# A change to a kernel

A Trainium2 kernel in raw Bass. Each change is traced through the code before it is run; then its result is given, and at the end why.

## The inputs

From the reference program:

~~~python
D_MODEL = 1024
BATCH = 1
SEQ = 512
DEPTH = 2
CHUNK = 64
Q_BLOCK = 128
EPS = 1e-6
MLA_HEADS = 6
MLA_Q_RANK = 256
MLA_KV_RANK = 128
MLA_NOPE = 64
MLA_ROPE = 32
MLA_V = 64
ROPE_THETA = 10000.0
DIFF_HEADS = 6
DIFF_QK = 32
DIFF_V = 2 * DIFF_QK
CH_HEADS = 4
CH_HD = 64
CH_LEFT = 8
CH_BAND = (CH_LEFT + 1) * CHUNK
REL_MAX = 256
N_REL = REL_MAX + CHUNK
MLA_WIDTH = MLA_HEADS * MLA_V
DIFF_WIDTH = DIFF_HEADS * DIFF_V
CH_WIDTH = CH_HEADS * CH_HD
MIX_WIDTH = MLA_WIDTH + DIFF_WIDTH + CH_WIDTH
IN_MLA = MLA_Q_RANK + MLA_KV_RANK + MLA_ROPE
IN_DIFF = 2 * DIFF_HEADS * 2 * DIFF_QK + DIFF_HEADS * DIFF_V
IN_CH = 3 * CH_WIDTH
IN_WIDTH = IN_MLA + IN_DIFF + IN_CH
D_FF = 2816
CONV_W = 3
DEPTH_2 = 1
N_HEADS_ATTN = 8
HEAD_DIM = 64
D_ATTN = N_HEADS_ATTN * HEAD_DIM
D_SSM = D_MODEL // 2
SSM_GROUP = 16
N_SSM_GROUPS = D_SSM // SSM_GROUP
SSM_STATE = 64
DT_MIN = 1e-3
DT_MAX = 1e-1
N_EXPERT_GROUPS = 4
EXPERTS_PER_GROUP = 8
TOP_K = 2
D_EXPERT = D_MODEL // 4
def setup_inputs(seed=0):
    out = dict(first_inputs(seed))
    for name, value in second_inputs(seed + 1).items():
        if name != "x":
            out[name + "_2"] = value
    return out
def setup_inputs(seed=0):
    import zlib
    import numpy as np
    out = dict(_drawn_inputs(seed))
    spreads = {}
    factors = {'mla_q_norm': 3.001,
     'mla_kv_norm': 2.957,
     'diff_norm': 3.172,
     'mla_out_norm': 2.887,
     'chunk_out_norm': 4.49,
     'norm_mix_g_2': 2.827,
     'q_norm_g_2': 7.855,
     'k_norm_g_2': 5.667,
     'ssm_A_re_2': 64.0,
     'ssm_B_im_2': 2.765,
     'ssm_C_re_2': 2.673,
     'b_router_group_2': 29.057,
     'b_router_expert_2': 8.0,
     'ssm_C_im_2': 2.835,
     'norm_ffn_g_2': 3.905}
    for name, (base, spread) in spreads.items():
        noise = np.random.default_rng([zlib.crc32(name.encode()), seed]).standard_normal(out[name].shape)
        drawn = base * np.exp(spread * noise) if base else spread * noise
        out[name] = __import__('jax').numpy.asarray(drawn.astype(out[name].dtype))
    for name, factor in factors.items():
        out[name] = (out[name] * factor).astype(out[name].dtype)
    return out
~~~

## The kernel

This version passes the check below. Parts that the changes do not touch are left out, as marked.

~~~python
import math
from contextlib import ExitStack
import concourse.bass as bass
from concourse import mybir
F32 = mybir.dt.float32
F32R = mybir.dt.float32r
I32 = mybir.dt.int32
ALU = mybir.AluOpType
ACT = mybir.ActivationFunctionType
AX_X = mybir.AxisListType.X
P = 128
T = 512
# ... lines 13 to 24 left out
CH_SCALE = CH_HD ** -0.5
# ... lines 26 to 65 left out
for _name, _n in (("ident", P), ("ones", P), ("block64", P), ("inv_freq", 1), ("phase", 1), ("sign", 1), ("eps", 1),
# ... lines 67 to 103 left out
assert 13 + 2 * SMALL.index(("uq", MLA_H - 1)) < FIRST_MLA - 4 and TOKEN_BLOCKS * NQ < 13
# ... lines 105 to 168 left out
SSM = D // 2
# ... lines 170 to 172 left out
YT = SSM // P
# ... lines 174 to 190 left out
for _name, _n in (("mix_norm", KD), ("ffn_norm", KD), ("q_gain", 1), ("k_gain", 1), ("b_forget", 1), ("d_skip", YT),
                  ("a_re", ST), ("a_im", ST), ("log_dt", ST), ("w_f", KD * FH), ("w_router", KD * NR), ("b_router", NR),
                  ("causal", P), ("before", P), ("place", 2 * NQ), ("base", NE), ("falling", NE), ("index", P), ("partition", 1), ("spare", 1), ("more_at", LISTS)):
# ... lines 194 to 197 left out
MID_TILES = [("u", 2), ("u", 3)] + [("g", n) for n in range(YT * 2)] + [("v", b, c) for b in range(2) for c in range(2)]
MID_TILES += [("g", n) for n in range(YT * 2, YT * 4)]
# ... lines 200 to 227 left out
def second_outputs():
# ... lines 229 to 236 left out
    for t in range(8):
# ... lines 238 to 240 left out
        elif t >= 2:
            out.append(("qk_sum", t - 2))
    out += [("qk_sum", 6), ("glu", 0), ("qk_sum", 7)]
    out += [("glu", m) for m in range(1, YT)] + [("pssm", m) for m in range(KD)]
# ... lines 245 to 255 left out
def last_use2(n):
# ... lines 257 to 260 left out
    if n < B2_PSSM:
        return "glu", YT - 1
# ... lines 263 to 277 left out
def build(nc, a, out):
    with ExitStack() as ctx:
# ... lines 280 to 381 left out
        us = part(YT * T).rearrange("p (c t) -> p c t", c=YT)
        ys = part(YT * T).rearrange("p (c t) -> p c t", c=YT)
# ... lines 384 to 389 left out
        y5 = [rstd[:, 0, :], rt_tiles[1]]
# ... lines 391 to 394 left out
        us_high = us_split.rearrange("p (k t) -> p k t", k=YT)
        ptb = [extra[:, 4 * n * T:4 * (n + 1) * T].rearrange("p (c t) -> p c t", c=NQ) for n in range(2)] + [us, ys]
# ... lines 397 to 405 left out
        part2 = [h_flat[:, 0:SLOT], ys.rearrange("p c t -> p (c t)"), h_flat[:, SLOT:2 * SLOT], extra[:, 0:SLOT]]
# ... lines 407 to 427 left out
        bmat = extra[:, 16 * T:18 * T].rearrange("p (a c n) -> p a c n", a=YT, c=2)
# ... lines 429 to 448 left out
        def c(name, n=None):
            lo, hi = CON[name]
            return con[:, lo:hi] if n is None else con[:, lo + n:lo + n + 1]
# ... lines 452 to 543 left out
        y_step = sem("y_step")
# ... lines 545 to 594 left out
        def _(sp):
# ... lines 596 to 654 left out
            sources.update({("g", 2 * n + 1): a["w2_g"][n] for n in range(2 * YT)})
# ... lines 656 to 670 left out
            def load_expert(e):
# ... lines 672 to 674 left out
                elif slot == EXPERT_SLOTS:
# ... lines 676 to 721 left out
        def _(pe):
# ... lines 723 to 729 left out
            def norm_sum(i, dst, *name, part=0):
                acc, pair = square_tiles(i, part)
                pe.wait_ge(summed, sums_at(i, KD - 2, part))
                pe.matmul(dst[:], c("ones"), acc, start=True, stop=False)
                pe.wait_ge(squares, squares_at(i, KD - 1, part))
                finish(pe.matmul(dst[:], c("ones"), pair[(KD - 1) % 2], start=False, stop=True), *name)
            pe.sem_inc(pe_done, PER_LAYER)
            pe.wait_ge(con_in, 16)
            for l in range(LAYERS):
                if l:
                    norm_sum(l * 2, bank[7], "norm", 0)
                else:
                    for k in range(KD):
                        pe.wait_ge(squares, squares_at(0, k))
                        ins = pe.matmul(bank[7][:], c("ones"), h[:, k, :], start=k == 0, stop=k == KD - 1)
# ... lines 745 to 788 left out
                for k in range(2):
                    ins = pe.matmul(bank[4][:], c("ones"), sq3[:, k, :], start=k == 0, stop=k == 1)
# ... lines 791 to 793 left out
                finish(pe.matmul(bank[3][:], c("ones"), sq3[:, 2, :], start=True, stop=True), "sum_kv", 0)
# ... lines 795 to 810 left out
                def up_tile(name, n):
# ... lines 812 to 819 left out
                    elif name == "uk":
# ... lines 821 to 831 left out
                for name in attention_order():
                    step, n = name[0], name[1]
                    if step == "scores":
# ... lines 835 to 839 left out
                        elif n == 0:
# ... lines 841 to 847 left out
                        elif kind == "diff":
# ... lines 849 to 856 left out
                    elif step == "token":
                        token_tile(*name[1:])
                    elif step in ("uq", "uk", "uv"):
                        up_tile(*name)
                    elif step == "turn":
# ... lines 862 to 888 left out
                for n, (lo, hi) in enumerate(OUT_NORM_TILES):
                    for k in range(lo, hi):
                        pe.wait_ge(out_squares, l * KD + (TILE_OF_PAIR.index(k) + 1))
                        ins = pe.matmul(bank[n][:], c("block64") if hi == lo + 1 else c("ones"), osq[:, k, :],
# ... lines 893 to 929 left out
                def ffn_out(m, lo, hi):
# ... lines 931 to 943 left out
                    elif hi == JF:
# ... lines 945 to 978 left out
            def mid_tile(i):
# ... lines 980 to 986 left out
                elif i < FIRST_QK + 2:
                    pe.wait_ge(g_out, i - 3)
                elif i >= FIRST_QK + 4:
# ... lines 990 to 1006 left out
            def state_outputs(pair):
                a_ = pair // 4
                pe.wait_ge(rotated, pair + 2)
                if pair % 4 == 0 and a_ >= 2:
                    pe.wait_ge(y_step, YSTEPS * (a_ - 2) + 1)
                for n in range(4):
                    for st in (pair, pair + 1):
                        r = st % 4 * SPC
                        ins = pe.matmul(bank[2 + a_ % 2][r:r + SPC, :], cmat[min(n, 2)][:, st, :], cs[st % 2][:, n, :],
# ... lines 1016 to 1041 left out
            for t in range(8):
# ... lines 1043 to 1053 left out
                elif t >= 2:
# ... lines 1055 to 1057 left out
            for m in range(YT):
                if m == 0:
                    pe.wait_ge(gelued, YT)
# ... lines 1061 to 1063 left out
                for k in range(YT):
                    ins = pe.matmul(bank[m if m < 2 else 4 + m][:], w[:, (m * YT + k) * P:(m * YT + k + 1) * P],
                                    ys[:, k, :], start=k == 0, stop=k == YT - 1)
# ... lines 1067 to 1072 left out
            for m in range(KD):
# ... lines 1074 to 1077 left out
                for k in range(YT):
                    if m == 0:
                        pe.wait_ge(h_split, SSM_SPLIT + k + 1)
                    ins = three2(bank[m % 2][:], n, slice((m % 4 * YT + k) * P, (m % 4 * YT + k + 1) * P),
                                 h_low[:, 4 + k, :], us_high[:, k, :], k == 0, k == YT - 1)
                finish(ins, "pssm", m)
            for name in attention2_order():
                step, n = name[0], name[1]
                if step == "scores2":
# ... lines 1087 to 1091 left out
                    elif n == 0:
# ... lines 1093 to 1098 left out
                elif step == "turn2":
# ... lines 1100 to 1155 left out
            for tc in range(NQ):
                dst, tok = bank[2][:, tc * NQ:(tc + 1) * NQ], slice(tc * P, (tc + 1) * P)
                pe.matmul(dst, acc[:, tok], c("ones")[:, 0:NQ], start=True, stop=False)
                ins = pe.matmul(dst, last_squares[(KD - 1) % 2][:, tok], c("ones")[:, 0:NQ], start=False, stop=True)
# ... lines 1160 to 1168 left out
            for j in range(NQ):
                ins = pe.matmul(bank[0][:, 0:NE], c("ones"), rt[:, 4, j, :], start=j == 0, stop=j == NQ - 1)
            finish(ins, "count", 0)
            for tc in range(NQ):
                for j in range(tc + 1):
                    ins = pe.matmul(bank[1][:, tc * NE:(tc + 1) * NE], c("ones") if j < tc else c2("before"), rt[:, 4, j, :],
# ... lines 1175 to 1267 left out
            for tc in range(NQ):
                for hf in range(2):
                    if tc == NQ - 1:
                        pe.wait_ge(y_evac, more * 2 + 2 * STEPS)
                    elif tc == 1:
                        pe.wait_ge(hidden, more + STEPS)
                    elif tc == 2:
# ... lines 1275 to 1279 left out
        def _(pool):
# ... lines 1281 to 1364 left out
            pool.wait_ge(gelued, YT)
# ... lines 1366 to 1417 left out
        def _(act):
            def root(i):
                act.activation(rstd[:, 0, :], bank[7][:], ACT.Ln, scale=1.0 / D, bias=c("eps")).then_inc(logs, 1)
                act.wait_ge(logs, i + 1)
                act.activation(rstd[:, 1, :], rstd[:, 0, :], ACT.Exp, scale=-0.5).then_inc(rstd_ready, 1)
            def square(i, k, part=0):
# ... lines 1424 to 1426 left out
                act.activation(pair[k % 2] if k else acc, x[:, k, :], ACT.Square, scale=c("final_norm", k) if part else 1.0)\
# ... lines 1428 to 1430 left out
            for k in range(KD):
                act.wait_ge(x_in[k * X_PARTS // KD], 16)
                act.activation(h[:, k, :], x[:, k, :], ACT.Square).then_inc(squares, 1)
            for l in range(LAYERS):
# ... lines 1435 to 1450 left out
                for t in range(14):
# ... lines 1452 to 1462 left out
                    elif t == 3:
# ... lines 1464 to 1466 left out
                        for k in range(3):
                            act.activation(sq3[:, k, :], cqkv[:, k, :], ACT.Square).then_inc(mla_squares, 1)
                    else:
                        scale = 1.0 if 7 <= t < 10 or t >= 12 else (c("diff_q", t - 4) if t < 7 else CH_SCALE)
                        dst = {4: 0, 5: 1, 6: 2, 7: 3, 8: 4, 9: 5, 10: 6, 11: 7, 12: 8, 13: 9}[t]
                        act.activation(qk[:, dst, :], bank[t % 4][:], ACT.Copy, scale=scale).then_inc(feature_out, 1)
                    if t % 2 and t < 13:
                        split_high((t + 3) // 2, (t + 3) // 2 % 2)
                def mla_roots():
                    act.wait_ge(pe_done, done(l, "sum_q", 0))
                    act.activation(tmp[2][:], bank[4][:], ACT.Ln, scale=1.0 / Q_RANK, bias=c("eps")).then_inc(mla_logs, 1)
                    act.wait_ge(pe_done, done(l, "sum_kv", 0))
                    act.activation(tmp[3][:], bank[3][:], ACT.Ln, scale=1.0 / KV_RANK, bias=c("eps")).then_inc(mla_logs, 1)
                    act.wait_ge(mla_logs, l * 2 + 2)
                    act.activation(tmp[2][:], tmp[2][:], ACT.Exp, scale=-0.5).then_inc(mla_rstd, 1)
                    act.activation(tmp[3][:], tmp[3][:], ACT.Exp, scale=-0.5).then_inc(mla_rstd, 1)
                def up_copy(name, n):
                    act.wait_ge(pe_done, done(l, name, n))
                    if name == "uq":
                        act.activation(qm[0:NOPE, n, :], bank[6][0:NOPE, :], ACT.Copy, scale=MLA_SCALE).then_inc(uq_out, 1)
# ... lines 1487 to 1502 left out
                for u, (kind, hd, m, i) in enumerate(MAPS):
# ... lines 1504 to 1508 left out
                    act.activation(probs[u % PBUF][:, 0:nk], probs[u % PBUF][:, 0:nk], ACT.Exp, bias=stat[:, 0, u:u + 1],
                                   scale=-1.0, accum_out=rsum[:, u:u + 1]).then_inc(exped, 1)
# ... lines 1511 to 1514 left out
                    elif t == 2:
                        mla_roots()
                    elif t == 5:
# ... lines 1518 to 1525 left out
                for n, k in enumerate(TILE_OF_PAIR):
# ... lines 1527 to 1529 left out
                    act.activation(osq[:, k, :], h[:, k, :], ACT.Square).then_inc(out_squares, 1)
                split_high(BLOCKS_PROJ, 0)
                for n, (lo, hi) in enumerate(OUT_NORM_TILES):
                    act.wait_ge(pe_done, done(l, "out_norm", n))
                    width = 64 if hi == lo + 1 else (hi - lo) * P
                    act.activation(orst[n][:], bank[n][:], ACT.Ln, scale=1.0 / width, bias=c("eps")).then_inc(out_logs, 1)
                for n in range(5):
                    act.wait_ge(out_logs, l * 5 + (n + 1))
                    act.activation(orst[n][:], orst[n][:], ACT.Exp, scale=-0.5).then_inc(out_rstd, 1)
# ... lines 1539 to 1551 left out
                def conv_tap(j, par_, ready, free):
                    for s in range(2):
                        act.wait_ge(pe_done, ready + s)
                        if free is not None:
                            act.wait_ge(ffn_act, free)
                        act.activation(conv[2 * par_ + s], bank[2 * par_ + s][:], ACT.Identity,
                                       scale=conv_g(2, s, j), bias=conv_g(3, s, j)).then_inc(conv_base, 1)
                def silu(par_, ready):
                    act.wait_ge(conv_done, ready)
                    act.activation(sil[par_], conv[2 * par_ + 1], ACT.Silu).then_inc(silued, 1)
                def conv_g(tap, s, j):
                    lo = PAR["conv_w"][0] + tap * 2 * JF + s * JF
                    if isinstance(j, int):
                        return par[:, lo + j:lo + j + 1]
                    return par[:, bass.ds(j + lo, 1)]
                split_high(SPLIT_FFN + 1, 1)
                for p, k in enumerate(TILE_ORDER[2]):
                    act.wait_ge(h_lowered, l * (3 * KD) + (2 * KD + p + 1))
                    act.activation(h_high[:, k, :], h_part[:, k, :], ACT.Copy).then_inc(h_split, 1)
                for j in range(2):
                    conv_tap(j, j, done(l, "ffn_in", j, 0), None)
                    split_high(SPLIT_FFN + j + 2, j)
                    silu(j, l * (2 * JF) + 2 * (j + 1))
                with act.Fori(1, LOOPED // 2) as r:
                    for s in range(2):
                        j = r * 2 + s
                        conv_tap(j, s, r * 4 + (done(l, "ffn_in", s, 0)), r * 2 + (l * JF + (s - 1)))
                        split_high(j + (SPLIT_FFN + 2), s)
                        silu(s, r * 4 + (l * (2 * JF) + 2 * (s + 1)))
                words = block_words(BLOCK_FFN_OUT)
                def act_high_parts(lo, hi):
                    for n in range(lo, hi):
                        act.wait_ge(act_lowered, l * JF + (n + 1))
                        act.activation(act_high[n], act_part[n], ACT.Copy).then_inc(act_split, 1)
                for j in range(LOOPED, JF - 2):
                    conv_tap(j, j % 2, done(l, "ffn_in", j, 0), l * JF + (j - 1))
                    split_high(SPLIT_FFN + j + 2, j % 2)
                    silu(j % 2, l * (2 * JF) + 2 * (j + 1))
                    act_high_parts(2 * (j - LOOPED), 2 * (j - LOOPED) + 2)
                conv_tap(JF - 2, 0, done(l, "ffn_in", JF - 2, 0), l * JF + (JF - 3))
                split_high(SPLIT_OUT, 0, words)
                silu(0, l * (2 * JF) + 2 * (JF - 1))
                conv_tap(JF - 1, 1, done(l, "ffn_in", JF - 1, 0), l * JF + (JF - 2))
                def out_high(n):
                    split_high(SPLIT_OUT + n, OUT_BUFFER[n], words)
                out_high(1)
                act_high_parts(EARLY, ACTS_FIRST)
                out_high(2)
                act_high_parts(ACTS_FIRST, JF - 1)
                silu(1, l * (2 * JF) + 2 * JF)
                act_high_parts(JF - 1, JF)
                out_high(3)
                act.preload_act_table_set("natural_log_exp_and_others")
                for m in range(KD):
                    if m < 2:
                        out_high(4 + m)
                    elif m + 1 < KD:
                        out_high(2 * m + 2)
                        out_high(2 * m + 3)
                    else:
                        split_high(SPLITS, 0, lo=PLAIN * 2 * P)
                    act.wait_ge(x_added, l * (2 * KD) + (KD + m + 1))
                    if l + 1 < LAYERS:
                        square(l * 2 + 2, m)
                    else:
                        square(FINAL, m)
                        square(FINAL, m, part=1)
            act.wait_ge(arrived[B2_S % RING], RING0 + 16 * (B2_S // RING + 1))
            act.activation(bmat.rearrange("p a c n -> p (a c n)"), ring[B2_S % RING][:, 0:2 * ST * SPC], ACT.Copy).then_inc(b_copied, 1)
            act.wait_ge(w_lowered, F_SPLIT)
            act.activation(wf_split[:, 0, :], wf_part[:, 0, :], ACT.Copy).then_inc(w_split, 1)
            act.wait_ge(pe_done, done2("norm2", 0))
            act.activation(sum_tiles[0], bank[7][:], ACT.Ln, scale=1.0 / D, bias=c("eps")).then_inc(final_log, 1)
            act.wait_ge(final_log, 1)
            act.activation(sum_tiles[1], sum_tiles[0], ACT.Exp, scale=-1.0).then_inc(final_act, 1)
            act.activation(rstd[:, 1, :], sum_tiles[0], ACT.Exp, scale=-0.5).then_inc(final_act, 1)
            act.wait_ge(final_step, 1)
            act.activation(sum_tiles[1], sum_tiles[2], ACT.Ln, scale=1.0 / D, bias=c("eps")).then_inc(final_log, 1)
            act.wait_ge(final_log, 2)
            act.activation(sum_tiles[3], sum_tiles[1], ACT.Exp, scale=-0.5).then_inc(final_act, 1)
# ... lines 1632 to 1637 stand in the diff
            def u_copy(t):
                act.wait_ge(pe_done, done2("u", t))
                act.activation(us[:, t, :], bank[t % 2][:], ACT.Copy).then_inc(u_out, 1)
            for p, k in enumerate(SPLIT_ORDER):
                act.wait_ge(h_lowered, H2_SPLITS + p + 1)
                act.activation(h2_high[:, k, :], h2_part[:, k, :], ACT.Copy).then_inc(h_split, 1)
            u_copy(0)
            u_copy(1)
            mid_weights(0)
            act.wait_ge(powers_out, 16 * ST)
            for i in range(FIRST_QK):
                name, n, *half = MID_TILES[i]
                if name == "u":
                    u_copy(n)
                    if n == 2:
                        mid_weights(1)
                elif name == "g":
                    act.wait_ge(pe_done, done2("g", n))
                    act.activation(gates[:, n, :], bank[i % 2][:], ACT.Sigmoid).then_inc(g_out, 1)
                else:
                    act.wait_ge(pe_done, done2(*MID_TILES[i]))
                    act.activation(va[:, 2 * half[0]:2 * half[0] + 2, n * 256:(n + 1) * 256],
                                   bank[i % 2][:].rearrange("p (c v) -> p c v", c=2), ACT.Copy).then_inc(g_out, 1)
# ... lines 1661 to 1667 stand in the diff
            def qk_square(t):
                act.wait_ge(qk_raw, t + 1)
                act.activation(qk_scale[:, t, :], qk_place[:, t, :], ACT.Square).then_inc(qk_sq, 1)
# ... lines 1671 to 1676 stand in the diff
            act.wait_ge(pe_done, done2("C", ST - 1))
            qk_square(0)
            qk_square(1)
            def qk_root(t):
                act.wait_ge(pe_done, done2("qk_sum", t))
                act.activation(qk_scale[:, t, :], bank[4 + t % 2][:], ACT.Ln, scale=1.0 / FD, bias=c("eps")).then_inc(qk_log, 1)
                act.wait_ge(qk_log, t + 1)
                act.activation(qk_scale[:, t, :], qk_scale[:, t, :], ACT.Exp, scale=-0.5).then_inc(qk_rst, 1)
            act.wait_ge(pe_done, done2("f", 0))
            act.activation(fg[0][0:FH, :], bank[4][0:FH, :], ACT.Identity, bias=c2("b_forget")[0:FH, :]).then_inc(f_out, 1)
            for t in range(2, 8):
                qk_copy(t)
                qk_square(t)
                if t == 3:
                    mid_weights(MID_BLOCKS - 1)
                if t == 2:
                    act.wait_ge(f_step, 2)
                    act.activation(fg[2][0:FH, :], fg[1][0:FH, :], ACT.Exp, scale=-1.0).then_inc(f_step, 1)
                    act.wait_ge(f_step, 3)
                    act.activation(fg[2][0:FH, :], fg[2][0:FH, :], ACT.Ln, bias=c("ones")[0:FH, 0:1]).then_inc(f_step, 1)
                if t >= 3:
                    qk_root(t - 3)
            for t in range(5, 8):
                qk_root(t)
            def weight_high2(n):
                act.wait_ge(w_lowered, REST_SPLIT + n)
                act.activation(high2[n][:], part2[n][:], ACT.Copy).then_inc(w_split, 1)
            def tile_high2(at, high, part_):
                act.wait_ge(h_lowered, at)
                act.activation(high, part_, ACT.Copy).then_inc(h_split, 1)
            def ssm_high(m):
                tile_high2(SSM_SPLIT + m + 1, h_low[:, 4 + m, :], h[:, 4 + m, :])
            weight_high2(0)
            for m in range(YT):
                act.wait_ge(pe_done, done2("glu", m))
                act.activation(us[:, m, :], bank[m if m < 2 else 4 + m][:], ACT.Sigmoid).then_inc(glu_sig, 1)
                if m:
                    ssm_high(m - 1)
            ssm_high(YT - 1)
            weight_high2(1)
            act.preload_act_table_set("natural_log_exp_and_others")
            def turn2(t):
                hd, i = divmod(t, NQ)
                act.wait_ge(pe_done, done2("turn2", t))
                if t % PAIR == 0 and hd >= 4:
                    act.wait_ge(pe_done, done2("heads2", hd // 2 - 2, NQ - 1))
                if t == 0:
                    act.wait_ge(glued, YT)
                act.activation(ptb[hd % 4][:, 0:i + 1, i * P:(i + 1) * P],
                               bank[3 + t % 2][:, 0:(i + 1) * P].rearrange("p (c q) -> p c q", q=P), ACT.Copy).then_inc(turned2, 1)
            for u in range(FH * NQ):
                nk = (u % NQ + 1) * P
                act.wait_ge(maxed2, u + 1)
                act.activation(probs2[:, u % PBUF2, 0:nk], probs2[:, u % PBUF2, 0:nk], ACT.Exp, bias=stat[:, 0, u:u + 1],
                               scale=-1.0, accum_out=rsum[:, u:u + 1]).then_inc(exped2, 1)
                if u >= LAG2:
                    turn2(u - LAG2)
                if u == PATTN_SPLIT + 6:
                    weight_high2(2)
            for t in range(FH * NQ - LAG2, FH * NQ):
                turn2(t)
            def attn_high_part(k):
                tile_high2(ATTN_SPLIT + k + 1, attn_high[:, k, :], attn_part[:, k, :])
            def early_expert(e):
                at = e * EXPERT_WORDS
                act.dma_start(experts[:, at:at + KD * 2 * DE], a["experts"][e, :, 0:KD * 2 * DE]).then_inc(expert_in[e], 16)
                act.dma_start(experts[:, at + KD * 2 * DE:at + EXPERT_WORDS], a["experts"][e, :, KD * 2 * DE:])\
                   .then_inc(expert_down_in[e], 16)
            for k in range(3):
                attn_high_part(k)
            act.wait_ge(pe_done, done2("heads2", FH // 2 - 1, NQ - 1))
            for e in range(1, EARLY_EXPERTS):
                early_expert(e)
            at = EARLY_EXPERTS * EXPERT_WORDS
            act.dma_start(experts[:, at:at + KD * 2 * DE], a["experts"][EARLY_EXPERTS, :, 0:KD * 2 * DE])\
               .then_inc(expert_in[EARLY_EXPERTS], 16)
            attn_high_part(3)
            weight_high2(3)
            for k in range(KD):
                tile_high2(MIXED_SPLIT + k + 1, mixed_both[:, KD + k, :], gates[:, KD + k, :])
# ... lines 1757 to 1767 left out
            act.activation(rs[:, 20, :], bank[2][:, 0:NQ * NQ].rearrange("p (c o) -> p c o", o=NQ)[:, :, 0], ACT.Ln, scale=1.0 / D,
                           bias=c("eps")).then_inc(logs, 1)
            act.wait_ge(logs, 2 * LAYERS + 1)
            act.activation(rs[:, 21, :], rs[:, 20, :], ACT.Exp, scale=-0.5).then_inc(rstd_ready, 1)
            act.wait_ge(rstd_ready, 2 * LAYERS + 1)
            for n in range(2 * NQ):
                act.wait_ge(pe_done, done2("ht", n))
                act.activation(ht[n // 2][:, n % 2 * T:(n % 2 + 1) * T], bank[3 + n % 3][:], ACT.Copy,
                               scale=rs[:, 21, n // 2:n // 2 + 1]).then_inc(turned_out, 1)
# ... lines 1777 to 1779 left out
            def act_x_turn(p):
                for hf in range(2):
# ... lines 1782 to 1784 left out
                    for k in range(4):
                        ins = act.activation(xgt[:, hf * T + k * P:hf * T + (k + 1) * P], bank[hf][:, k * P:(k + 1) * P], ACT.Copy,
                                             scale=c2("ffn_norm", 4 * hf + k))
# ... lines 1788 to 1802 left out
        def _(dve):
# ... lines 1804 to 1888 left out
            for l in range(LAYERS):
# ... lines 1890 to 1938 left out
                def rope(src, dst, scale, n):
                    if n:
                        dve.wait_ge(roped, l * (MLA_H + 2) + (n + 1))
                    dve.scalar_tensor_tensor(rope_tmp[0][64:96, :], src[64:96, :], scale, trig[64:96, :], ALU.mult, ALU.mult)\
                       .then_inc(rope_step, 1)
                    dve.scalar_tensor_tensor(rope_tmp[1][64:96, :], src[96:128, :], scale, trig[96:128, :], ALU.mult, ALU.mult)\
# ... lines 1945 to 1955 left out
                for n in range(4, FEATURE_BLOCKS + 1):
# ... lines 1957 to 1959 left out
                    elif l == 0 and n < FEATURE_BLOCKS:
# ... lines 1961 to 2018 left out
                for t, (kind, _, _, maps) in enumerate(PBLOCKS):
# ... lines 2020 to 2028 left out
                    elif t == 4:
                        split_proj(BLOCKS_PROJ - 1)
                    elif t == 5:
# ... lines 2032 to 2060 left out
                for n, (lo, hi) in enumerate(OUT_NORM_TILES):
                    dve.wait_ge(out_rstd, l * 5 + (n + 1))
                    for k in range(lo, hi):
                        p = TILE_OF_PAIR.index(k)
# ... lines 2065 to 2138 left out
                for m in range(KD):
# ... lines 2140 to 2143 left out
                    elif m + 1 < KD:
# ... lines 2145 to 2150 left out
                    elif m + 1 < KD:
# ... lines 2152 to 2164 left out
                   .then_inc(w_masked, 1)
            def lower_block(n, part_, at):
                dve.wait_ge(w_masked, at)
                dve.tensor_tensor(w_low[n % RING][:], ring[n % RING][:], part_, ALU.subtract).then_inc(w_lowered, 1)
            def split_mid(b):
                if b >= 2:
                    dve.wait_ge(pe_done, done2(*MID_TILES[2 * b - 3]))
                mask_block(B2_MID + b, mid_part[b % 2])
                lower_block(B2_MID + b, mid_part[b % 2], MID_SPLIT + b)
            def split_tile2(at, src, part_, low):
                dve.tensor_scalar(part_.bitcast(I32), src.bitcast(I32), HIGH_BITS, None, ALU.bitwise_and).then_inc(h_masked, 1)
                dve.wait_ge(h_masked, at)
                dve.tensor_tensor(low, src, part_, ALU.subtract).then_inc(h_lowered, 1)
            w_f = c2("w_f")
            dve.tensor_scalar(wf_part[:, 0, :].bitcast(I32), w_f.bitcast(I32), HIGH_BITS, None, ALU.bitwise_and).then_inc(w_masked, 1)
            dve.wait_ge(w_masked, F_SPLIT)
            dve.tensor_tensor(wf_split[:, 1, :], w_f, wf_part[:, 0, :], ALU.subtract).then_inc(w_lowered, 1)
            dve.tensor_scalar(s5[:, 16, 0:1], c2("q_gain"), FD ** -0.5, None, ALU.mult).then_inc(r_step, 1)
            dve.wait_ge(r_step, 1)
            def mix_c():
                slot = B2_S % RING
                dve.wait_ge(arrived[slot], RING0 + 16 * (B2_S // RING + 1))
                at = 2 * ST * SPC
                cre, cim = (ring[slot][:, at + n * ST * SPC:at + (n + 1) * ST * SPC].rearrange("p (s c) -> p s c", s=ST) for n in range(2))
                cr, ci, nci = (v.rearrange("p (s o) -> p s o", o=1).to_broadcast([P, ST, SPC]) for v in (s5cr, s5ci, s5nci))
                straight, negative, cross = cmat
                dve.tensor_tensor(straight, cre, cr, ALU.mult).then_inc(cmix_step, 1)
                dve.tensor_tensor(negative, cim, ci, ALU.mult).then_inc(cmix_step, 1)
                dve.tensor_tensor(cross, cre, nci, ALU.mult).then_inc(cmix_step, 1)
                dve.wait_ge(cmix_step, 2)
                dve.tensor_tensor(straight, straight, negative, ALU.subtract).then_inc(cmix_step, 1)
                dve.wait_ge(cmix_step, 4)
                dve.tensor_tensor(negative, cim, cr, ALU.mult).then_inc(cmix_step, 1)
                dve.wait_ge(cmix_step, 5)
                dve.tensor_tensor(cross, cross, negative, ALU.subtract).then_inc(cmix_step, 1)
                dve.wait_ge(cmix_step, 6)
                dve.tensor_scalar(negative, straight, -1.0, None, ALU.mult).then_inc(cmixed, 1)
            mix_c()
            dve.wait_ge(final_act, 2)
            dve.wait_ge(pe_done, done2("norm2", 1))
            dve.tensor_tensor(sum_tiles[2], bank[6][:], sum_tiles[1], ALU.mult).then_inc(final_step, 1)
            dve.wait_ge(final_act, 3)
            dve.tensor_tensor(rstd[:, 0, :], rstd[:, 1, :], sum_tiles[3], ALU.mult).then_inc(final_step, 1)
            dve.wait_ge(final_step, 2)
            for k in range(KD + 1):
                if k < KD:
                    dve.scalar_tensor_tensor(h[:, k, :], x[:, k, :], both_gains[:, k:k + 1], rstd[:, 0, :], ALU.mult, ALU.mult)\
                       .then_inc(normed, 1)
                if k > PLAIN:
                    dve.wait_ge(normed, 2 * LAYERS * KD + k)
                    split_tile2(H2_SPLITS + k - PLAIN, h[:, k - 1, :], h2_part[:, k - 1, :], h_low[:, k - 1, :])
            dve.wait_ge(pe_done, done2("plain", 2))
            for k in range(PLAIN):
                split_tile2(H2_SPLITS + KD - PLAIN + k + 1, h[:, k, :], h2_part[:, k, :], h_low[:, k, :])
            split_mid(0)
            def scan(st):
                w, z = wtab[st % 2], zs[st % 2]
                pre, pim = bank[4 + 2 * (st % 2)], bank[5 + 2 * (st % 2)]
                dve.wait_ge(powers_in[st % 2], 16 * (st // 2 + 1))
                if st >= 2:
                    dve.wait_ge(rotated, st - 1)
                dve.wait_ge(pe_done, done2("B", st, 1))
                dve.tensor_tensor(z[:, 0, :], w[:, 0, :], pre[:], ALU.mult).then_inc(z_step, 1)
                dve.tensor_tensor(z[:, 1, :], w[:, 0, :], pim[:], ALU.mult).then_inc(z_step, 1)
                dve.wait_ge(z_step, 6 * st + 2)
                dve.tensor_tensor(pim[:], w[:, 1, :], pim[:], ALU.mult).then_inc(z_step, 1)
                dve.tensor_tensor(pre[:], w[:, 1, :], pre[:], ALU.mult).then_inc(z_step, 1)
                dve.wait_ge(z_step, 6 * st + 3)
                dve.tensor_tensor(z[:, 0, :], z[:, 0, :], pim[:], ALU.add).then_inc(z_step, 1)
                dve.wait_ge(z_step, 6 * st + 4)
                dve.tensor_tensor(z[:, 1, :], z[:, 1, :], pre[:], ALU.subtract).then_inc(z_step, 1)
                decay = s5r[:, st:st + 1].to_broadcast([P, T])
                for k in range(2):
                    dve.wait_ge(z_step, 6 * st + 5 + k)
                    dve.tensor_tensor_scan(z[:, k, :], decay, z[:, k, :], 0.0, ALU.mult, ALU.add).then_inc(z_ready, 1)
            next_mid = [1]
            def y_do(a_, k, ins):
                ins.then_inc(y_step, 1)
                dve.wait_ge(y_step, YSTEPS * a_ + k)
            def y_poly(a_):
# ... lines 2245 to 2255 stand in the diff
            for st in range(ST):
                if st and st % 2 == 0:
                    split_mid(next_mid[0])
                    next_mid[0] += 1
                elif st in (1, 3, 7, 11):
                    split_mid(next_mid[0])
                    next_mid[0] += 1
                scan(st)
# ... lines 2264 to 2273 stand in the diff
            dve.tensor_scalar(fg[1][0:FH, :], fg[0][0:FH, :], -1.0, None, ALU.mult).then_inc(f_step, 1)
            dve.wait_ge(f_step, 1)
            dve.tensor_tensor(fg[1][0:FH, :], fg[0][0:FH, :], fg[1][0:FH, :], ALU.max)
            dve.tensor_scalar(fg[0][0:FH, :], fg[0][0:FH, :], 0.0, None, ALU.min).then_inc(f_step, 1)
            dve.wait_ge(f_step, 4)
            dve.tensor_tensor(fg[0][0:FH, :], fg[0][0:FH, :], fg[2][0:FH, :], ALU.subtract).then_inc(f_step, 1)
            dve.wait_ge(f_step, 5)
            dve.memset(fg[2][0:FH, :], 1.0).then_inc(f_step, 1)
            dve.wait_ge(f_step, 6)
            dve.tensor_tensor_scan(fg[3][0:FH, :], fg[2][0:FH, :], fg[0][0:FH, :], 0.0, ALU.mult, ALU.add).then_inc(f_step, 1)
            dve.wait_ge(f_step, 7)
            dve.tensor_scalar(fg[4][0:FH, :], fg[3][0:FH, :], -1.0, None, ALU.mult).then_inc(f_step, 1)
            split_mid(MID_BLOCKS - 1)
            def mask_weights2(n):
                mask_block(B2_PSSM + n, part2[n])
            def lower_weights2(n):
                lower_block(B2_PSSM + n, part2[n], REST_SPLIT + n)
            def normalise_qk(t, s_):
                dst = qa if t < 4 else ka
                gain = s5[:, 16, 0:1] if t < 4 else c2("k_gain")
                r = 64 * s_
                dve.wait_ge(qk_rst, t + 1)
                dve.scalar_tensor_tensor(dst[0:FD, 2 * (t % 4) + s_, :], qk_place[r:r + 64, t, :], gain[r:r + 64, :],
                                         qk_scale[r:r + 64, t, :], ALU.mult, ALU.mult).then_inc(qk_norm, 1)
            dve.wait_ge(pe_done, done2("k", 3))
            mask_weights2(0)
            lower_weights2(0)
            for m_ in range(YT):
                dve.wait_ge(glu_sig, m_ + 1)
                dve.tensor_tensor(us[:, m_, :], ys[:, m_, :], us[:, m_, :], ALU.mult).then_inc(glued, 1)
                dve.wait_ge(glued, m_ + 1)
                split_tile2(SSM_SPLIT + m_ + 1, us[:, m_, :], h[:, 4 + m_, :], us_high[:, m_, :])
            mask_weights2(1)
            lower_weights2(1)
            for m_ in range(KD):
                dve.wait_ge(pe_done, done2("pssm", m_))
                dve.tensor_tensor(gates[:, KD + m_, :], gates[:, KD + m_, :], bank[m_ % 2][:], ALU.mult).then_inc(ssm_mixed, 1)
                normalise_qk(m_ % 2 * 4 + m_ // 2, 0)
                normalise_qk(m_ % 2 * 4 + m_ // 2, 1)
            def scale2(u):
                nk = (u % NQ + 1) * P
                dve.wait_ge(exped2, u + 1)
                dve.reciprocal(stat[:, 1, u:u + 1], rsum[:, u:u + 1]).then_inc(inv2, 1)
                dve.wait_ge(inv2, u + 1)
                p0 = probs2[:, u % PBUF2, 0:nk]
                dve.tensor_scalar(p0, p0, stat[:, 1, u:u + 1], None, ALU.mult).then_inc(scaled2, 1)
            def head2(n):
                dve.wait_ge(pe_done, done2("heads2", n, NQ - 1))
                dve.tensor_copy(h[:, n, :], bank[5 + n % 2][:]).then_inc(head_out2, 1)
            for u in range(FH * NQ):
                nk = (u % NQ + 1) * P
                dve.wait_ge(pe_done, done2("scores2", u))
                if u == 0:
                    dve.wait_ge(mask_made, 2 * LAYERS + 2)
                if u >= PBUF2:
                    dve.wait_ge(pe_done, done2("turn2", u - PBUF2))
                dve.tensor_tensor_reduce(probs2[:, u % PBUF2, 0:nk], causal_row[:, T - nk:T], bank[SCORE_BANKS[u % NSB]][:, 0:nk],
                                         -1.0, 3.0e38, ALU.add, ALU.min, stat[:, 0, u:u + 1]).then_inc(maxed2, 1)
                if u:
                    scale2(u - 1)
                if u >= HEAD_EVAC2 and (u - HEAD_EVAC2) % PAIR == 0:
                    head2((u - HEAD_EVAC2) // PAIR)
                if u == PATTN_SPLIT:
                    mask_weights2(2)
                elif u == PATTN_SPLIT + 3:
                    lower_weights2(2)
            scale2(FH * NQ - 1)
            def split_attn(k):
                dve.wait_ge(head_out2, k + 1)
                split_tile2(ATTN_SPLIT + k + 1, h[:, k, :], attn_part[:, k, :], h_low[:, k, :])
            for n in range((FH * NQ - 1 - HEAD_EVAC2) // PAIR + 1, FH // 2):
                head2(n)
                if n == FH // 2 - 2:
                    for k in range(n + 1):
                        split_attn(k)
            split_attn(FH // 2 - 1)
            mask_weights2(3)
            lower_weights2(3)
            def split_mixed(m_):
                dve.wait_ge(mixed, m_ + 1)
# ... lines 2354 to 2446 left out
            rows = c2("index").rearrange("p (o r) -> p o r", o=1).to_broadcast([P, 2 * NQ, P])
            columns = c2("index")[:, 0:LISTS].rearrange("p (o r) -> p o r", o=1).to_broadcast([P, 2 * NQ, LISTS])
# ... lines 2449 to 2478 left out
            def dve_y(p):
                for hf in range(2):
# ... lines 2481 to 2483 left out
                    elif p == STEPS - 1:
                        dve.wait_ge(y_out[0], STEPS // 2 * 16)
                    elif p >= 2:
# ... lines 2487 to 2512 left out
GELU_AT = [8, 14, 20]
HEAD_EVAC2 = VALUE_LAG2 + PAIR + NQ
PATTN_SPLIT = 6
YSTEPS = 4
# ... lines 2517 to 2519 left out
def layout(inputs):
# ... lines 2521 to 2539 left out
    put("ones", 1)
    put("block64", np.kron(np.eye(2, dtype=f), np.ones((64, 64), f)))
# ... lines 2542 to 2547 left out
    sign = np.ones((P, 1), f)
# ... lines 2549 to 2626 left out
    put2("index", np.arange(P)[None, :])
# ... lines 2628 to 2634 left out
    a["w2_g"] = np.stack([tiles(w2[:, gcol + 256 * n:gcol + 256 * n + 256], 256) for n in range(2 * YT)])
    b_part = np.zeros((P, YT, 2, P), f)
    c_part = np.zeros((P, 2, ST, SPC), f)
    for gi in range(SG):
        st, half_ = divmod(gi, 2)
# ... lines 2640 to 2651 left out
    rest = square(two("w_glu"), YT) + square(two("w_proj_ssm"), 4) + square(two("w_proj_attn"), 4)
# ... lines 2653 to 2670 left out
~~~

## The check

Each version is built for the chip and then run in the instruction-level simulator with its race detector on. The run must end, and the outputs must be finite and agree with the reference within bounds. A version can fail by a data race, a semaphore race, a deadlock, NaN or inf, wrong values, a read of memory that it has not written, or a refusal by the build. The simulator fills memory that was never written with NaN and refuses most reads of bytes that still belong to an earlier tile.

## Change 1, to the kernel above

~~~diff
--- before.py
+++ after.py
@@ -1632,6 +1632,11 @@
             def mid_weights(b):
                 act.wait_ge(w_lowered, MID_SPLIT + b)
                 act.activation(mid_high[b % 2][:], mid_part[b % 2], ACT.Copy).then_inc(w_split, 1)
+            def gelu_square(a_):
+                act.wait_ge(y_step, YSTEPS * a_ + 1)
+                act.activation(y5[0], ys[:, a_, :], ACT.Square).then_inc(y_step, 1)
+                act.wait_ge(y_step, YSTEPS * a_ + 2)
+                act.activation(y5[0], y5[0], ACT.Identity, scale=0.044715, bias=c("ones")[:, 0:1]).then_inc(y_step, 1)
             def gelu_sigmoid(a_):
                 act.wait_ge(y_step, YSTEPS * a_ + YSTEPS)
                 act.activation(y5[1], y5[1], ACT.Sigmoid, scale=2.0 * math.sqrt(2.0 / math.pi)).then_inc(y_sig, 1)
@@ -1661,7 +1666,9 @@
                 if i % 2:
                     mid_weights((i + 3) // 2)
                 if i in GELU_AT:
-                    gelu_sigmoid(GELU_AT.index(i))
+                    gelu_square(GELU_AT.index(i))
+                elif i - 1 in GELU_AT:
+                    gelu_sigmoid(GELU_AT.index(i - 1))
             def qk_copy(t):
                 act.wait_ge(pe_done, done2(*MID_TILES[FIRST_QK + t]))
                 act.activation(qk_place[:, t, :], bank[(0, 1, 6, 7)[t % 4]][:], ACT.Copy).then_inc(qk_raw, 1)
@@ -1671,6 +1678,7 @@
             act.wait_ge(rotated, ST)
             qk_copy(0)
             qk_copy(1)
+            gelu_square(YT - 1)
             gelu_sigmoid(YT - 1)
             mid_weights(MID_BLOCKS - 2)
             act.preload_act_table_set("natural_log_exp_and_others")
@@ -2245,11 +2253,11 @@
                 dve.wait_ge(pe_done, done2("C", 4 * a_ + 3))
                 y = ys[:, a_, :]
                 y_do(a_, 1, dve.scalar_tensor_tensor(y, us[:, a_, :], c2("d_skip", a_), bank[2 + a_ % 2][:], ALU.mult, ALU.add))
-                y_do(a_, 2, dve.tensor_tensor(y5[0][:], y, y, ALU.mult))
+            def y_cube(a_):
                 if a_:
                     dve.wait_ge(gelued, a_)
-                y_do(a_, 3, dve.tensor_scalar(y5[0][:], y5[0][:], 0.044715, 1.0, ALU.mult, ALU.add))
-                y_do(a_, 4, dve.tensor_tensor(y5[1], y5[0][:], y, ALU.mult))
+                dve.wait_ge(y_step, YSTEPS * a_ + 3)
+                y_do(a_, 4, dve.tensor_tensor(y5[1], y5[0], ys[:, a_, :], ALU.mult))
             def y_gelu(a_):
                 dve.wait_ge(y_sig, a_ + 1)
                 dve.tensor_tensor(ys[:, a_, :], ys[:, a_, :], y5[1], ALU.mult).then_inc(gelued, 1)
@@ -2264,10 +2272,13 @@
                 if st >= 5 and st % 4 == 1:
                     y_poly(st // 4 - 1)
                 if st >= 6 and st % 4 == 2:
+                    y_cube(st // 4 - 1)
+                if st >= 7 and st % 4 == 3:
                     y_gelu(st // 4 - 1)
             split_mid(next_mid[0])
             assert next_mid[0] == MID_BLOCKS - 3
             y_poly(YT - 1)
+            y_cube(YT - 1)
             split_mid(MID_BLOCKS - 2)
             y_gelu(YT - 1)
             dve.wait_ge(f_out, 1)
~~~

### Trace

1. The diff, hunk by hunk.
 - ACT helpers: new `gelu_square(a_)`. It waits `y_step` 4a+1, squares `ys[:, a_, :]` into `y5[0]` (`rstd[:, 0, :]`), increments, waits 4a+2, then does Identity with scale 0.044715 and bias 1, and increments.
 - ACT tile loop: `gelu_square` at `i in GELU_AT`, and `gelu_sigmoid` one tile later.
 - ACT after `qk_copy(1)`: `gelu_square(YT - 1)` goes before the sigmoid.
 - DVE `y_poly`: loses steps 2 and 3. New `y_cube` waits `gelued`, waits `y_step` 4a+3, and writes `y5[1]` as step 4.
 - DVE `st` loop: `y_cube` takes the `st % 4 == 2` place, and `y_gelu` moves to `st % 4 == 3`. The tail gets `y_cube(YT - 1)`.

2. Count of `y_step`. For a_=0: DVE step 1 gives 1, ACT Square waits 1 and gives 2, ACT Identity waits 2 and gives 3, and DVE `y_cube` waits 3 and gives 4. `gelu_sigmoid(0)` waits 4·0+4 = 4. For a_=3 the values are 13, 14, 15, 16. Only one increment is outstanding at any value, since each one is issued after a wait for the previous value. PE's wait `YSTEPS * (a_ - 2) + 1` still means that the bank has been read by step 1. The counting closes.

3. Does ACT overwrite `y5[0]` while it is still read? The reader is `y_cube(a_-1)`, whose completion gives 4a. ACT waits for 4a+1, which is reachable only after that. For a_=0, the DVE reads of `rstd[:, 0, :]` were the `normed` instructions. DVE waits for `normed` up to `2 * LAYERS * KD + KD` before the last of the first group of splits, and ACT waits for every `h_lowered` of that set before this point. Readers in omitted lines cannot be judged.

4. Is `y5[1]` free when `y_cube(a_)` writes it? `if a_: dve.wait_ge(gelued, a_)` moved with the write, so `y_gelu(a_-1)` has finished. ACT's in-place Sigmoid on it precedes that through `y_sig`. The wait for step 1 of the same `ys` tile comes with `y_step` 4a+3.

5. Operands: Square and Identity on SBUF fp32, and the bias is `c("ones")[:, 0:1]`, a [128,1] column filled by `put("ones", 1)`. The scale is an immediate. Result: 0.044715·y² + 1, then times y, the former polynomial. Legal, and the values match.

6. Now the order between the two queues, which needs the constants. `SSM = D // 2` = 512, so YT = 4. `MID_TILES` before the qk tiles: 2 u, 8 g, 4 v, 8 g = 22 entries, indices 0 to 21, so `FIRST_QK` should be 22. ST: 32 groups, with `st, half_ = divmod(gi, 2)`, give 16 states.
 Cross-check through the splits: inside the loop `split_mid` runs for even st = 2,4,...,14 (7 times) and for st = 1,3,7,11 (4 times), so blocks 1 to 11 are split. `next_mid[0]` ends at 12, and `assert next_mid[0] == MID_BLOCKS - 3` gives 15 blocks, hence 30 tiles = 22 + 8 qk tiles. ACT's `mid_weights((i + 3) // 2)` for odd i = 1..21 gives blocks 2..12, then `MID_BLOCKS - 2` = 13 follows. Everything agrees.

7. First trip, a_=0. DVE: `y_poly(0)` at st=5, and `y_cube(0)` at st=6 after `scan(6)`, with `split_mid(5)` issued at the top of st=6. ACT: `gelu_square(0)` after i=8, whose earlier need is `mid_weights(5)` at i=7. That is available. Then i=9 calls `mid_weights(6)` before `gelu_sigmoid(0)`. Block 6 is split at the top of st=7, and `y_gelu(0)` comes at the end of st=7, after that split. ACT can proceed, and this closes.

8. Middle trip, a_=1. `y_poly(1)` is at st=9. `y_cube(1)` is at st=10 after `split_mid(8)`. ACT's `gelu_square(1)` after i=14 needs block 8 at i=13, which is available. At i=15 ACT needs block 9, then does `gelu_sigmoid(1)`. Block 9 is split at the top of st=11, and `y_gelu(1)` is at the end of st=11. It closes again.

9. Last in-loop trip, a_=2. `y_poly(2)` is at st=13. `y_cube(2)` is at st=14 after `split_mid(11)`, and ACT's square after i=20 needs block 11 at i=19. That passes. At i=21 the ACT body runs `if i % 2: mid_weights((i + 3) // 2)` = `mid_weights(12)`, and only then `elif i - 1 in GELU_AT: gelu_sigmoid(2)`. `mid_weights(12)` begins with `act.wait_ge(w_lowered, MID_SPLIT + 12)`. Which instruction raises `w_lowered` to that value? `split_mid(12)` on DVE. Where is it? st=15 is odd and not in (1, 3, 7, 11), so no split occurs there. Block 12 is the `split_mid(next_mid[0])` after the loop.

10. DVE at st=15: `if st >= 7 and st % 4 == 3: y_gelu(15 // 4 - 1)` = `y_gelu(2)`, which starts with `dve.wait_ge(y_sig, 3)`. `y_sig` reaches 3 only through `gelu_sigmoid(2)`, which stands behind `mid_weights(12)` in ACT's queue. ACT and DVE are strict FIFO by the Trainium skill's PSUM page (PSUM — Partial Sum Buffer), so neither wait can be passed by a later instruction. DVE waits for ACT's sigmoid, and ACT waits for DVE's split: a cycle.

11. Could another increment open it? `w_lowered` counts one per lowered block. `lower_block` for block b is preceded by a `w_masked` wait at `MID_SPLIT + b`, so `split_mid(11)` leaves it at `MID_SPLIT + 11`, one short. Later increments, such as those of `lower_weights2`, are further down the same DVE stream. `y_sig` has only the sigmoid shown. Before the change, `gelu_sigmoid(2)` stood at i=20, ahead of `mid_weights(12)`, and `y_gelu(2)` at st=14, so no cycle existed.

12. Remaining place: the tail, `y_poly(3)`, `y_cube(3)`, `split_mid(13)`, `y_gelu(3)`. ACT runs `gelu_square(3)` then `gelu_sigmoid(3)`, then `mid_weights(13)`. `y_cube(3)` needs only the square, and the sigmoid precedes the block-13 wait. This part would be sound, but it is never reached.

13. Weighing: counts, operands, values and buffer reuse hold as far as the lines are printed. The a_=2 trip is expected to stop on every schedule, with DVE held at `y_sig` 3 and ACT at `w_lowered` `MID_SPLIT + 12`. The forecast is a deadlock.

Verdict before the run: it deadlocks (chance of passing: 3 in 100).

### Result

The version deadlocked.

~~~text
DeadlockException: Deadlock detected!
simulate(): machine quiescent with 46 timeline(s) still parked — deadlock:
  core 0 I-10641: parked on SemWait { wait: SyncWait { sync_type: semaphore, id: 100, ant_name: Some("pe_done"), wait_mode: sem_ge_imm, wait_value: Some(1004), wait_reg: None }, receive_overhead_ns: 35 }
  core 0 I-12763: parked on SemWait { wait: SyncWait { sync_type: semaphore, id: 156, ant_name: Some("w_lowered"), wait_mode: sem_ge_imm, wait_value: Some(119), wait_reg: None }, receive_overhead_ns: 8 }
  core 0 I-16943: parked on SemWait { wait: SyncWait { sync_type: semaphore, id: 193, ant_name: Some("y_sig"), wait_mode: sem_ge_imm, wait_value: Some(3), wait_reg: None }, receive_overhead_ns: 7 }
  core 0 I-333: parked on SemWait { wait: SyncWait { sync_type: semaphore, id: 100, ant_name: Some("pe_done"), wait_mode: sem_ge_imm, wait_value: Some(996), wait_reg: None }, receive_overhead_ns: 0 }
  core 0 I-7529: parked on SemWait { wait: SyncWait { sync_type: semaphore, id: 157, ant_name: Some("w_split"), wait_mode: sem_ge_imm, wait_value: Some(119), wait_reg: None }, receive_overhead_ns: 29 }
[cut]
~~~

## Trying a fix

Steps 9 and 10 found it: `y_sig` 3 is DVE's `y_gelu(2)`, and `w_lowered` 119 is ACT's `mid_weights(12)`, queued before `gelu_sigmoid(2)`. The repair must put the sigmoid ahead of that wait; reordering at `i - 1 in GELU_AT` covers every loop trip. The message is cut.

~~~diff
--- before.py
+++ after.py
@@ -1664,10 +1664,10 @@
                     act.activation(va[:, 2 * half[0]:2 * half[0] + 2, n * 256:(n + 1) * 256],
                                    bank[i % 2][:].rearrange("p (c v) -> p c v", c=2), ACT.Copy).then_inc(g_out, 1)
+                if i - 1 in GELU_AT:
+                    gelu_sigmoid(GELU_AT.index(i - 1))
                 if i % 2:
                     mid_weights((i + 3) // 2)
                 if i in GELU_AT:
                     gelu_square(GELU_AT.index(i))
-                elif i - 1 in GELU_AT:
-                    gelu_sigmoid(GELU_AT.index(i - 1))
             def qk_copy(t):
                 act.wait_ge(pe_done, done2(*MID_TILES[FIRST_QK + t]))
~~~

`gelu_sigmoid(2)` needs `y_step` 12, which DVE reaches in `y_cube(2)` before it waits for `y_sig` 3. DVE then reaches `split_mid(12)`. For blocks 6, 9 and 12 the split always follows the matching `y_cube`, so the moved sigmoid adds no later wait, and no count changes. The remaining risk is a race or a stall in the tail with `y_cube(3)` before `split_mid(13)`, hidden until now; its printed waits close. Chance of passing: 91 in 100.

The patched version passed the check.

The pass confirms that the block-12 wait ahead of the sigmoid was the fault; the patch cures it. The try's word "must" is too strong: by the printed lines, splitting block 12 on DVE ahead of `y_gelu(2)` would break the cycle too. The patch gives up neither the move to ACT nor the later sigmoid, and adds no wait: blocks 6, 9 and 12 are split after the matching `y_cube` anyway. The tail already has this order. That 119 belongs to `mid_weights(12)` rests on the unprinted `MID_SPLIT`, and the tail's PE order on left-out lines. The patched version was not run on a chip.

## Why change 1 failed

The rule is each queue's program order: the code gives the order, and the Trainium skill's PSUM page states strict FIFO for ScalarE and VectorE. Before the change `gelu_sigmoid(2)` stood at `i` = 20, ahead of block 12's wait, so DVE could leave its loop and split that block. A chip would hang too (not run).

The trace in hindsight. The forecast of a deadlock was right, and steps 9 and 10 decided it. A recount of the splits agrees: 7 even and 4 odd trips, blocks 1 to 11, after `split_mid(0)`.

Step 12 is false in "`y_cube(3)` needs only the square": it also waits `gelued` 3, from `y_gelu(2)` earlier on the same DVE queue. The patched version meets that wait.

Step 3 leaned on left-out readers of `rstd[:, 0, :]` and on the unprinted `SPLIT_ORDER`. Step 6 inferred 16 states and `FIRST_QK` = 22. The patched version, with the same buffers, settles the reuse doubt for the simulator only.

To carry over. When a producer-consumer step between two in-order queues is moved, list for every trip, the last above all, the other waits that now precede it on each queue, and check that none is met only by work placed after the partner's wait.
